# A change to a kernel

A Trainium2 kernel in Tile. Each change is traced through the code before it is run; then its result is given, and at the end why.

## The inputs

From the reference program:

~~~python
D_MODEL = 1024
BATCH = 1
SEQ = 1024
DEPTH = 1
D_MIX = D_MODEL
D_A = D_MIX // 2
D_B = D_MIX - D_A
N_HEADS_A = 8
HEAD_DIM_A = D_A // N_HEADS_A
N_GROUPS_B = 8
GROUP_DIM_B = D_B // N_GROUPS_B
CHUNK = 128
CONV_WIDTH = 31
D_IN = 2 * D_A + 2 * D_B
D_FF = -(-8 * D_MODEL // (3 * 256)) * 256
N_MOD = 6
EPS = 1e-6
kernel_name = "hybrid_sgu_conformer_conv_adaln_block"
_drawn_inputs = setup_inputs
def setup_inputs(seed: int = 0) -> dict:
    key = jax.random.key(seed)
    ks = jax.random.split(key, 24)
    f32 = jnp.float32
    nrm = lambda k, shape, s: jax.random.normal(k, shape, f32) * s
    L = DEPTH
    return {
        "x": jax.random.normal(ks[0], (BATCH, SEQ, D_MODEL), f32),
        "c": jax.random.normal(ks[1], (BATCH, D_MODEL), f32),
        "ada_w": nrm(ks[2], (L, D_MODEL, N_MOD * D_MODEL), D_MODEL ** -0.5),
        "ada_b": nrm(ks[3], (L, N_MOD * D_MODEL), 0.02),
        "norm1_g": 1.0 + nrm(ks[4], (L, D_MODEL), 0.05),
        "w_in": nrm(ks[5], (L, D_MODEL, D_IN), D_MODEL ** -0.5),
        "b_in": nrm(ks[6], (L, D_IN), 0.02),
        "a_ln_g": 1.0 + nrm(ks[7], (L, D_A), 0.05),
        "a_ln_b": nrm(ks[8], (L, D_A), 0.02),
        "a_spatial_w": nrm(ks[9], (L, N_HEADS_A, CHUNK, CHUNK), CHUNK ** -0.5),
        "a_spatial_b": 1.0 + nrm(ks[10], (L, N_HEADS_A, CHUNK), 0.1),
        "b_conv_w": nrm(ks[11], (L, CONV_WIDTH, D_B), CONV_WIDTH ** -0.5),
        "b_conv_b": nrm(ks[12], (L, D_B), 0.02),
        "b_gn_g": 1.0 + nrm(ks[13], (L, D_B), 0.05),
        "b_gn_b": nrm(ks[14], (L, D_B), 0.02),
        "out_norm_a_g": 1.0 + nrm(ks[15], (L, D_A), 0.05),
        "out_norm_b_g": 1.0 + nrm(ks[16], (L, D_B), 0.05),
        "w_out": nrm(ks[17], (L, D_MIX, D_MODEL), D_MIX ** -0.5),
        "norm2_g": 1.0 + nrm(ks[18], (L, D_MODEL), 0.05),
        "w_ffn_in": nrm(ks[19], (L, D_MODEL, 2 * D_FF), D_MODEL ** -0.5),
        "w_ffn_out": nrm(ks[20], (L, D_FF, D_MODEL), D_FF ** -0.5),
        "ada_f_w": nrm(ks[21], (D_MODEL, 2 * D_MODEL), D_MODEL ** -0.5),
        "ada_f_b": nrm(ks[22], (2 * D_MODEL,), 0.02),
        "norm_f_g": 1.0 + nrm(ks[23], (D_MODEL,), 0.05),
    }
def setup_inputs(seed=0):
    import zlib
    import numpy as np
    out = dict(_drawn_inputs(seed))
    spreads = {}
    factors = {'b_in': 6.08,
     'a_ln_g': 5.605,
     'a_ln_b': 31.421,
     'b_conv_b': 6.118,
     'b_gn_g': 2.796,
     'b_gn_b': 8.0,
     'out_norm_a_g': 3.285,
     'out_norm_b_g': 3.325,
     'a_spatial_b': 3.05,
     'norm2_g': 4.228,
     'ada_f_b': 2.718}
    for name, (base, spread) in spreads.items():
        noise = np.random.default_rng([zlib.crc32(name.encode()), seed]).standard_normal(out[name].shape)
        drawn = base * np.exp(spread * noise) if base else spread * noise
        out[name] = __import__('jax').numpy.asarray(drawn.astype(out[name].dtype))
    for name, factor in factors.items():
        out[name] = (out[name] * factor).astype(out[name].dtype)
    return out
~~~

## The kernel

This version passes the check below. Parts that the changes do not touch are left out, as marked.

~~~python
from contextlib import ExitStack, contextmanager, nullcontext
import concourse.bass as bass
import concourse.tile as tile
from concourse import mybir
from concourse._compat import with_exitstack
F32 = mybir.dt.float32
F32R = mybir.dt.float32r
BF16 = mybir.dt.bfloat16
AF = mybir.ActivationFunctionType
ALU = mybir.AluOpType
P = 128
S = 1024
D = 1024
KD = D // P
H = 512
DA = 512
NH = 8
CW = 31
HALO = CW - 1
DFF = 2816
NF = DFF // P
EPS = 1e-6
ROUNDS = (4, 4, 3)
N_ACT = 12
N_W = 8
N_RAW = 4
N_TMP = 5
N_EV = 10
N_AHEAD = 12
N_FILL = 8
N_POOL_TAPS = (6, 6)
SHIFT1, SCALE1, GATE1, SHIFT2, SCALE2, GATE2, SHIFTF, SCALEF = range(8)
_COLS = [
    ("ada_b", 64), ("norm1_g", 8), ("norm2_g", 8), ("norm_f_g", 8), ("b_in", 16),
    ("a_ln_g", 4), ("a_ln_b", 4), ("b_conv_b", 4), ("b_gn_g", 4), ("b_gn_b", 4),
    ("out_norm_a_g", 4), ("out_norm_b_g", 4), ("b_conv_w", 4 * CW),
    ("sel_tok", 4), ("sel_grp", 16), ("sel_hl", 1),
]
_OFF = {}
_n = 0
for _name, _w in _COLS:
    _OFF[_name] = _n
    _n += _w
NCOL = _n
def tile_order():
    n = N_AHEAD + N_FILL
    whole = {round(i * (NF - 1) / (NF - n - 1)): n + i for i in range(NF - n)}
    begun = iter(range(n))
    return [whole[i] if i in whole else next(begun) for i in range(NF)]
ENGINES = ("PE", "DVE", "Activation", "Pool", "SP")
SIGNAL = {"PE": 0.043, "DVE": 0.024, "Activation": 0.024, "Pool": 0.068, "SP": 0.05}
TABLES = ("Sqrt", "Silu", "Sigmoid", "Gelu")
TABLE_LOAD = 1.295
LOAD_WAIT, STORE_WAIT, LOAD_RATE, STORE_RATE = 2.05, 1.29, 350e3, 376e3
LOAD_GAP, STORE_GAP, TURN_GAP = 0.07, 0.24, 0.3
DMA_ISSUE = 0.44
DMA_AHEAD = 0.5
CLOCK_WINDOW = 3.4133
class Step:
    def __init__(self, ins, n):
        self.ins, self.n = ins, n
        self.engine = str(ins.engine).split(".")[-1]
        self.kind = type(ins).__name__[4:]
        self.reads = [operand(a) for a in ins.ins if getattr(a, "bass_ap", None) is not None]
        self.writes = [operand(a) for a in ins.outs if getattr(a, "bass_ap", None) is not None]
        self.before, self.after, self.slots = set(), [], []
        self.table = None
        if self.engine == "Activation":
            func = str(ins.func).split(".")[-1]
            self.table = func if func in TABLES else None
        self.dma = self.kind == "DMACopy"
        if self.dma:
            self.load = self.writes[0].space != bass.MemoryType.DRAM
            self.bytes = 4
            for _, count in ins.outs[0].bass_ap.ap:
                self.bytes *= count
        self.issue, self.finish, self.port = duration(self)
        self.partial = self.engine == "PE" and (self.reads[0].box[1] - self.reads[0].box[0] < P
                                                or self.reads[1].width < P)
class Operand:
    pass
def operand(a):
# ... lines 83 to 87 left out
    for _, count in ap.ap[1:]:
        o.width *= count
    o.f32 = str(ap.dtype).split(".")[-1] == "float32"
    (pitch, parts), rest = ap.ap[0], ap.ap[1:]
    p0 = ap.offset // pitch if pitch else 0
    f0 = ap.offset - p0 * pitch
    o.box = (p0, p0 + parts, f0, f0 + sum((count - 1) * step for step, count in rest if step > 0) + 1)
    return o
def meet(a, b):
    return a[0] < b[1] and b[0] < a[1] and a[2] < b[3] and b[2] < a[3]
def covers(a, b):
    return a[0] <= b[0] and a[1] >= b[1] and a[2] <= b[2] and a[3] >= b[3]
def duration(s):
    width = max([o.width for o in s.reads + s.writes] or [0])
    two_in = sum(o.space == "SB" for o in s.reads) >= 2
    if s.engine == "PE":
        n, m = s.writes[0].width, s.reads[1].width
        if not s.reads[0].f32:
            t = n / 512 * 0.2267
        else:
            k = s.reads[0].box[1] - s.reads[0].box[0]
            t = {128: 0.219, 32: 0.068}.get(m, 0.109 if k > 64 else 0.055) * n / 128
        return t, t + 0.176, 0
    if s.engine == "Activation":
        psum = any(o.space == bass.MemoryType.PSUM for o in s.reads)
        t = 0.238 + width * 0.0007 if psum else 0.2 + width * 0.00085
        return (t + 0.1, t + 0.105, 0) if len(s.writes) > 1 else (t - 0.097, t + 0.009, 0)
    if s.engine == "DVE":
        if s.kind in ("Memset", "BNStatsAggregate"):
            return 0.09, 0.18, 0
        if s.kind == "BNStats":
            return 0.61, 0.7, 0
        if s.kind == "Reciprocal":
            t = 0.95 if width >= 128 else 0.17
            return t - 0.08, t + 0.011, 0
        if s.kind == "TensorTensor":
            t, port = 0.138 + width * 0.00106, two_in
        elif s.ins.is_scalar_tensor_tensor:
            if len(s.writes) > 1:
                return 1.148, 1.238, 1.068
            t = 0.205 + width * 0.001055 if width >= 256 else 0.15 + width * 0.0015
            port = sum(o.space == "SB" for o in s.reads if o.width > 1 or width == 1) >= 2
        elif s.reads[0].space == "SB" and s.writes[0].space == "SB":
            t, port = 0.533 * width / 512, True
        else:
            t, port = 0.78, False
# ... lines 134 to 142 left out
class Graph:
    def __init__(self, instructions, edges, stacked, reusing):
        self.steps = []
        uses, live, tiles, order, bank = {}, {}, {}, {}, {}
        for ins in instructions:
            if not type(ins).__name__.startswith("Inst"):
                continue
            s = Step(ins, len(self.steps))
            for operands, written in ((s.reads, False), (s.writes, True)):
                for o in operands:
                    if not hasattr(o.tile, "tag"):
                        continue
                    if o.name not in live:
                        live[o.name], uses[o.name], tiles[o.name] = [], [], o.tile
                        if o.tile.tag and o.space != bass.MemoryType.DRAM:
                            order.setdefault(o.tile.tag, []).append(o.name)
                    kept = []
                    for other, wrote, box in live[o.name]:
# ... lines 161 to 177 left out
        for later, earlier in edges:
# ... lines 179 to 185 left out
        self.bufs = {tag: tiles[names[0]].tag_meta.bufs for tag, names in order.items()}
# ... lines 187 to 194 left out
        def layout(pools):
            places, base = [], 0
            for pool in pools:
                for tag in order:
                    if f"_{pool}_" in tag:
                        for k in range(self.bufs[tag]):
                            places.append((tag, k, base, base + size[tag]))
                            base += size[tag]
            return places
# ... lines 204 to 208 left out
    def __init__(self, graph):
        self.g = graph
        self.free = {tag: [None if (tag, k) in graph.reuse else (0.0, []) for k in range(bufs)]
                     for tag, bufs in graph.bufs.items()}
        self.holds = {tag: [None] * bufs for tag, bufs in graph.bufs.items()}
        self.next = dict.fromkeys(graph.order, 0)
        self.taken, self.released, self.left = {}, {}, {n: len(u) for n, u in graph.uses.items()}
        self.waits_for = {new: list(old) for new, old in graph.reuse.items()}
        self.in_use = sum(len(graph.order[tag]) for tag in graph.stacked)
        self.follows = []
    def earliest(self, tag):
        known = [k for k, f in enumerate(self.free[tag]) if f is not None]
        return min(known, key=lambda k: self.free[tag][k][0]) if known else None
    def blocked_on(self, step):
        t = 0.0
        for name in step.slots:
            tag = self.g.tag_of[name]
            if name in self.taken:
                t = max(t, self.taken[name][1])
            elif self.g.order[tag][self.next[tag]] != name or self.earliest(tag) is None:
                return tag, t
            else:
                t = max(t, self.free[tag][self.earliest(tag)][0])
        return None, t
# ... lines 233 to 246 left out
    def release(self, step, time):
        woken = []
        for name in step.slots:
            self.left[name] -= 1
            self.released[name] = max(self.released.get(name, 0.0), time)
            if not self.left[name]:
                tag = self.g.tag_of[name]
                self.free[tag][self.taken[name][0]] = self.released[name], [name]
                self.in_use -= tag in self.g.stacked
                woken.append(tag)
        return woken
# ... lines 258 to 271 left out
    def __init__(self, throttled=False):
        self.free = dict.fromkeys(ENGINES, 0.0)
        self.port = self.queue = 0.0
        self.last, self.partial = None, False
        self.throttled, self.active = throttled, {}
# ... lines 277 to 322 left out
    need, at = [len(s.before) for s in g.steps], [0.0] * count
# ... lines 324 to 327 left out
    def arrive(n):
        tag, t = slots.blocked_on(g.steps[n])
        if tag is not None:
            parked[tag].append(n)
            return
        heapq.heappush(waiting[g.steps[n].engine], (max(at[n], t), n))
    def wake(tags):
        for tag in tags:
            again, parked[tag] = parked[tag], []
            for n in again:
                arrive(n)
# ... lines 339 to 341 left out
    for _ in range(count):
# ... lines 343 to 373 left out
    before = [sorted(s.before) for s in g.steps]
    need, at, tail = [len(s.after) for s in g.steps], [0.0] * count, [0.0] * count
# ... lines 376 to 386 left out
    for _ in range(count):
# ... lines 388 to 407 left out
def fix_order(tc, edges, stacked, reusing, rounds=3):
# ... lines 409 to 411 left out
    for _ in range(rounds):
# ... lines 413 to 415 left out
    for steps in best[1].values():
        for earlier, later in zip(steps, steps[1:]):
            tc.add_manual_dep(later.ins, earlier.ins.name,
# ... lines 419 to 421 left out
def block_kernel(ctx: ExitStack, tc: tile.TileContext, xT, c, ada, cols, vbias, bs, wsp,
                 wv, wu, wk, wvg, wo, wf, wfo, wfl, cst, out):
    nc = tc.nc
    V, A, G, PE = nc.vector, nc.scalar, nc.gpsimd, nc.tensor
    edges = []
    @contextmanager
    def issue_after(ins):
        n = len(nc.cur_bb.bb.instructions)
        yield
        edges.extend((i.name, ins.name) for i in nc.cur_bb.bb.instructions[n:] if i.engine == ins.engine)
    const = ctx.enter_context(tc.tile_pool(name="const", bufs=1))
    sb = ctx.enter_context(tc.tile_pool(name="sb", bufs=1))
    ps = ctx.enter_context(tc.tile_pool(name="ps", bufs=3, space=bass.MemoryType.PSUM))
    hbm = ctx.enter_context(tc.tile_pool(name="hbm", bufs=1, space=bass.MemoryType.DRAM))
    stage = ExitStack()
    mid = stage.enter_context(tc.tile_pool(name="mid", bufs=1))
    front = stage.enter_context(tc.tile_pool(name="front", bufs=1))
    def mm_bank(name):
        return ps.tile([P, 512], F32, tag="mm", name=name)
    def cv_bank(name):
        return ps.tile([P, 512], F32, tag="cv", name=name, bufs=2)
    def gn_bank(name):
        return ps.tile([P, 512], F32, tag="gn", name=name, bufs=2)
    def nrm_bank(name):
        return ps.tile([P, 512], F32, tag="nrm", name=name, bufs=1)
    def act_tile(name, half=1):
        if half == 0:
            return sb.tile([P, 2, H], F32R, tag="act0", name=name, bufs=8)
        return mid.tile([P, 2, H], F32R, tag="act", name=name, bufs=N_ACT)
    def f32_tile(name):
        return mid.tile([P, 2 * H], F32, tag="act", name=name, bufs=N_ACT)
    def tmp(name, dt=F32):
        return front.tile([P, H], dt, tag="tmp", name=name, bufs=N_TMP)
    def hs(half):
        return slice(half * H, (half + 1) * H)
    c_row = sb.tile([P, D], F32, tag="raw", name="c_row", bufs=N_RAW)
    c_load = nc.sync.dma_start(c_row[0:1, :], c).ins
    colt = const.tile([P, NCOL], F32, name="colt")
    xs = [const.tile([P, S], F32, name=f"x{k}") for k in range(KD)]
    with issue_after(c_load):
        for k in range(KD):
            nc.sync.dma_start(xs[k][:, hs(0)], xT[k, :, hs(0)])
        nc.sync.dma_start(colt, cols)
    def col(name, i=0):
        o = _OFF[name] + i
        return colt[:, o:o + 1]
    ones = const.tile([P, 1], F32, name="ones")
    V.memset(ones, 1.0)
    epst = const.tile([P, 1], F32, name="epst")
    V.memset(epst, EPS)
    cact = const.tile([P, D], F32, name="cact")
    for h in range(2):
        cb = cv_bank(f"c{h}")
        PE.matmul(cb, ones[0:1].broadcast_to([1, P]), c_row[0:1, hs(h)], start=True, stop=True)
        silu = A.activation(cact[:, hs(h)], cb, AF.Silu).ins
    warm = const.tile([P, 1], F32, name="warm")
    with issue_after(silu):
        A.activation(warm, epst, AF.Sqrt)
    cond = const.tile([P, 64], F32, name="cond")
    ada_dma = {}
    def ada_cols(i, n=1, pool=False, dst=None):
        for j in range(i, i + n):
            raw = dst
            if raw is None:
                raw = sb.tile([P, D], F32, tag="raw", name=f"ada{j}", bufs=N_RAW)
            ada_dma[j] = nc.sync.dma_start(raw, ada[j])
            if pool:
                G.tensor_tensor(raw, raw, cact, op=ALU.mult)
                A.activation(raw, raw, AF.Copy, accum_out=cond[:, j:j + 1])
                continue
            V.scalar_tensor_tensor(raw, raw, 1.0, cact, op0=ALU.mult, op1=ALU.mult,
                                   accum_out=cond[:, j:j + 1])
    def ccol(m, k, n=1):
        return cond[:, m * 8 + k:m * 8 + k + n]
    def bcol(m, k, n=1):
        o = _OFF["ada_b"] + m * 8 + k
        return colt[:, o:o + n]
    def finish_shift(m, k, n):
        V.tensor_tensor(ccol(m, k, n), ccol(m, k, n), bcol(m, k, n), op=ALU.add)
    def finish_scale(m, gname, k, n):
        o = _OFF[gname] + k
        V.tensor_tensor(ccol(m, k, n), ccol(m, k, n), bcol(m, k, n), op=ALU.add)
        V.scalar_tensor_tensor(ccol(m, k, n), ccol(m, k, n), 1.0, colt[:, o:o + n],
                               op0=ALU.add, op1=ALU.mult)
    def weights(src, name, lo_eng, tag="w"):
        raw = sb.tile([P, 1024], F32, tag="raw", name=f"raw_{name}", bufs=N_RAW)
        nc.sync.dma_start(raw, src)
        pool, bufs = (sb, N_W) if tag == "w" else (mid, N_ACT)
        hi = pool.tile([P, 1024], F32R, tag=tag, name=f"wh_{name}", bufs=bufs)
        lo = pool.tile([P, 1024], F32R, tag=tag, name=f"wl_{name}", bufs=bufs)
        step_background()
        A.activation(hi, raw, AF.Copy)
        lo_eng.tensor_tensor(lo, raw, hi.bitcast(F32), op=ALU.subtract)
        return hi, lo
    background = []
    last = {}
    def step_background():
        if background:
            background.pop(0)()
    def flush_background():
        while background:
            step_background()
    def mm3(acc, st, mv, start, stop):
        (shi, slo), (mhi, mlo) = st, mv
        PE.matmul(acc, shi, mhi, start=start, stop=False)
        PE.matmul(acc, slo, mhi, start=False, stop=False)
        PE.matmul(acc, shi, mlo, start=False, stop=stop)
    def unit(w, k, width=128):
        return w[0][:, k * width:(k + 1) * width], w[1][:, k * width:(k + 1) * width]
    def full(a):
        return a[:, 0, :], a[:, 1, :]
    def modulated(half, k, r, m_shift, m_scale, name, pool_lo=False, keep=None):
        t = tmp(f"t_{name}")
        V.scalar_tensor_tensor(t, xs[k][:, hs(half)], ccol(m_scale, k), r,
                               op0=ALU.mult, op1=ALU.mult)
        h = act_tile(name, half)
        if pool_lo or keep is not None:
            A.activation(t, t, AF.Identity, bias=ccol(m_shift, k))
            A.activation(h[:, 0, :], t, AF.Copy)
            (G if pool_lo else V).tensor_tensor(h[:, 1, :], t, h[:, 0, :].bitcast(F32), op=ALU.subtract)
            if keep is not None:
                nc.sync.dma_start(keep, t)
            return h
        A.activation(h[:, 0, :], t, AF.Identity, bias=ccol(m_shift, k))
        last["modulated"] = V.scalar_tensor_tensor(
            h[:, 1, :], t, ccol(m_shift, k), h[:, 0, :].bitcast(F32),
            op0=ALU.add, op1=ALU.subtract).ins
        return h
    def rstd(srcs, n, name, groups, add_eng, copy=False, size=H, tmp=tmp, bank=None):
        bank = (bank or nrm_bank)(f"ssq_{name}")
        nq = size // P
        rows = slice(0, nq * 32)
        acc = bank[rows, 0:P]
        k = 0
        for g, count in enumerate(groups):
            run = None
            for _ in range(count):
                t = tmp(f"sq_{name}_{k}")[:, 0:size]
                A.activation(t, srcs[k], AF.Square)
                if run is None:
                    run = t
                else:
                    add_eng.tensor_tensor(run, run, t, op=ALU.add)
                k += 1
            for q in range(nq):
                PE.matmul(acc[q * 32:(q + 1) * 32], ones.broadcast_to([P, 32]), run[:, q * P:(q + 1) * P],
                          start=g == 0, stop=g == len(groups) - 1)
        rt = sb.tile([P, P], F32, tag="rt", name=f"rt_{name}", bufs=2)[rows]
        A.activation(rt, acc, AF.Sqrt, bias=epst[rows], scale=1.0 / n)
        V.reciprocal(rt, rt)
        for q in range(nq):
            last["rstd"] = PE.matmul(
                bank[:, q * P:(q + 1) * P], col("sel_tok", q)[rows].broadcast_to([nq * 32, P]),
                rt, start=True, stop=True).ins
        if not copy:
            return bank[:, 0:size]
        r = front.tile([P, H], F32, tag="s", name=f"r_{name}", bufs=4)
        A.activation(r, bank, AF.Copy)
        return bank[:, 0:size], r
    def x_half(half):
        return [xs[k][:, hs(half)] for k in range(KD)]
    ypad = [front.tile([P, HALO + S], F32, name=f"ypad{j}") for j in range(4)]
    for j in range(4):
        G.memset(ypad[j][:, 0:HALO], 0.0)
    def glu(j, half, pv, pg):
        sg = front.tile([P, H], F32, tag="vn", name=f"sg{j}_{half}", bufs=4)
        A.activation(sg, pg, AF.Sigmoid, bias=col("b_in", 12 + j))
        o = HALO + half * H
        V.scalar_tensor_tensor(ypad[j][:, o:o + H], pv, col("b_in", 8 + j), sg,
                               op0=ALU.add, op1=ALU.mult)
    wt = front.tile([P, NH, P], F32, name="wt")
    bst = front.tile([P, 4, P], F32, name="bst")
    vb = front.tile([P, DA], F32R, name="vb")
    vsel = front.tile([P, 1], F32R, name="vsel")
    cstt = front.tile([P, P + 64], F32, name="cstt")
    gcen, gind = cstt[:, 0:P], cstt[:, P:]
    def load_mixer_operands():
        nc.sync.dma_start(wt, wsp)
        G.affine_select(out=wt, in_=wt, compare_op=ALU.is_ge, fill=0.0, base=0,
                        pattern=[[0, NH], [1, P]], channel_multiplier=-1)
        for e in range(2):
            nc.sync.dma_start(bst[e * 64:(e + 1) * 64], bs[e].partition_broadcast(64))
        raw = tmp("vb_raw")
        nc.sync.dma_start(raw, vbias.partition_broadcast(P))
        A.activation(vb, raw, AF.Copy)
        V.tensor_tensor(vb[32:33], raw[32:33], vb[32:33].bitcast(F32), op=ALU.subtract)
        A.activation(vsel, col("sel_hl"), AF.Copy)
        nc.sync.dma_start(cstt, cst)
    def spatial_bias():
        for q in range(2):
            rs = mm_bank(f"rs{q}")
            PE.matmul(rs, ones.broadcast_to([P, P]), wt[:, 4 * q:4 * q + 4, :], start=True, stop=True)
            for hh in range(4):
                hd = 4 * q + hh
                e, hp = hd % 2, hd // 2
                rows = slice(e * 64, (e + 1) * 64)
                V.scalar_tensor_tensor(bst[rows, hp, :], rs[rows, hh * P:(hh + 1) * P],
                                       col("a_ln_b", hp)[rows], bst[rows, hp, :],
                                       op0=ALU.mult, op1=ALU.add)
    r1a_bank, r1a = rstd(x_half(0), D, "n1_0", (1,) * 8, None, True)
    h1 = [[None] * KD, [None] * KD]
    alloc = [cv_bank] * 2 + [gn_bank] * 2 + [mm_bank] * 3 + [nrm_bank]
    acc = {(j, vg): alloc[2 * j + vg](f"p{j}_{vg}") for j in range(4) for vg in range(2)}
    gain = const.tile([P, KD], F32, name="gain")
    V.scalar_tensor_tensor(gain, bcol(SCALE1, 0, KD), 1.0, colt[:, _OFF["norm1_g"]:_OFF["norm1_g"] + KD],
                           op0=ALU.add, op1=ALU.mult)
    for k in range(KD):
        for m, g in ((SCALE1, 0), (SHIFT1, 1)):
            ada_cols(m * 8 + k, dst=ypad[(2 * k + g) % 4][:, HALO:HALO + D])
        w_k = weights(wk[k], f"k{k}", V)
        A.activation(ccol(SCALE1, k), ccol(SCALE1, k), AF.Identity, bias=gain[:, k:k + 1], scale=col("norm1_g", k))
        A.activation(ccol(SHIFT1, k), ccol(SHIFT1, k), AF.Identity, bias=bcol(SHIFT1, k))
        t = tmp(f"t_h1_0_{k}")
        V.tensor_tensor(t, xs[k][:, hs(0)], r1a_bank if k == 0 else r1a, op=ALU.mult)
        h = h1[0][k] = act_tile(f"h1_0_{k}", 0)
        A.activation(h[:, 0, :], t, AF.Identity, bias=ccol(SHIFT1, k), scale=ccol(SCALE1, k))
        A.activation(t, t, AF.Identity, bias=ccol(SHIFT1, k), scale=ccol(SCALE1, k))
        V.tensor_tensor(h[:, 1, :], t, h[:, 0, :].bitcast(F32), op=ALU.subtract)
        for j in range(4):
            for vg in range(2):
                mm3(acc[j, vg], unit(w_k, 4 * vg + j), full(h), k == 0, k == KD - 1)
    first_phase_loaded = ada_dma[SHIFT1 * 8 + KD - 1].ins
    for j in range(4):
        glu(j, 0, acc[j, 0], acc[j, 1])
    def vg_proj(half, js, after=None, split=0):
        for j in js:
            pr = []
            for vg in range(2):
                w = weights(wvg[2 * j + vg], f"vg{half}{vg}_{j}", G)
                b = mm_bank(f"p{half}{vg}_{j}")
                for k in range(KD):
                    late = after is not None and vg * KD + k >= split
                    with nullcontext():
                        mm3(b, unit(w, k), full(h1[half][k]), k == 0, k == KD - 1)
                pr.append(b)
            glu(j, half, *pr)
    vn = [None, None]
    vw = []
    def v_proj(half, between=None):
        mv = const.tile([P, 4, 2], F32, name=f"mv{half}")
        sd = const.tile([P, 4], F32, name=f"sd{half}")
        vn[half] = [front.tile([P, H], F32, tag="vn", name=f"vn{half}_{i}", bufs=4) for i in range(4)]
        if not vw:
            vw.extend(weights(wv[i], f"v_{i}", G) for i in range(4))
        for tch in range(4):
# ... lines 667 to 675 left out
            st = front.tile([P, 6], F32, tag="bn", name=f"bn{half}_{tch}", bufs=4)
# ... lines 677 to 688 left out
    def ya_part(half, j):
        return ya[half][j // 2][:, hs(j % 2)]
    uw = []
    def u_proj(half):
        ya[half] = [f32_tile(f"ya{half}_{i}") for i in range(2)]
        for j in range(4):
            if half == 0:
                uw.append(weights(wu[j], f"u_{j}", G))
            pu = mm_bank(f"pu{half}_{j}")
            for k in range(KD):
                mm3(pu, unit(uw[j], k), full(h1[half][k]), k == 0, k == KD - 1)
            A.activation(ya_part(half, j), pu, AF.Gelu, bias=col("b_in", j))
# ... lines 701 to 715 left out
    def branch_out(half, srcs, gname, name, ssq_groups, add_eng, lo_eng):
        r = rstd(srcs, DA, name, ssq_groups, add_eng)
        res = []
        for j in range(4):
            t = tmp(f"yn_{name}_{j}")
            V.scalar_tensor_tensor(t, srcs[j], col(gname, j), r, op0=ALU.mult, op1=ALU.mult)
            a = act_tile(f"y_{name}_{j}", half)
            A.activation(a[:, 0, :], t, AF.Copy)
            lo_eng.tensor_tensor(a[:, 1, :], t, a[:, 0, :].bitcast(F32), op=ALU.subtract)
            res.append(a)
        return res
    def a_out(half):
        return branch_out(half, [ya_part(half, j) for j in range(4)],
                          "out_norm_a_g", f"a{half}", (4,), G, G)
    conv_s = [None, None]
    def conv(half, jp, n_pool):
        if jp == 0:
            conv_s[half] = [front.tile([P, H], F32, tag="s", name=f"s{half}_{j}", bufs=4)
                            for j in range(4)]
        conv_pair(half, jp, n_pool, conv_s[half])
    def b_out(half):
        return branch_out(half, conv_s[half], "out_norm_b_g", f"b{half}",
                          (2, 2) if half == 0 else (4,), G, V)
    def conv_pair(half, jp, n_pool, s):
        o = half * H
        js = (2 * jp, 2 * jp + 1)
        accs = {j: cv_bank(f"cv{half}_{j}") for j in js}
        def tap_ops(j, tap):
            return ypad[j][:, o + tap:o + tap + H], col("b_conv_w", j * CW + tap)
        for tap in range(n_pool):
            for j in js:
                src, wc = tap_ops(j, tap)
                if tap == 0:
                    A.activation(s[j], src, AF.Identity, bias=col("b_conv_b", j), scale=wc)
                    continue
                prod = front.tile([P, H], F32, tag="ctmp", name=f"cp{half}_{j}_{tap}", bufs=2)
                A.activation(prod, src, AF.Copy, scale=wc)
                G.tensor_tensor(s[j], s[j], prod, op=ALU.add)
        for tap in range(n_pool, CW):
            for j in js:
                src, wc = tap_ops(j, tap)
                if tap > n_pool:
                    V.scalar_tensor_tensor(accs[j], src, wc, accs[j],
                                           op0=ALU.mult, op1=ALU.add)
                elif n_pool:
                    V.tensor_scalar(accs[j], src, wc, None, op0=ALU.mult)
                else:
                    V.tensor_scalar(accs[j], src, wc, col("b_conv_b", j),
                                    op0=ALU.mult, op1=ALU.add)
        for j in js:
            if n_pool:
                V.tensor_tensor(s[j], s[j], accs[j], op=ALU.add)
            else:
                A.activation(s[j], accs[j], AF.Copy)
        with tc.high_priority():
            group_norm(half, jp, js, s)
    def group_norm(half, jp, js, s):
        sqs = {}
        bank = {j: gn_bank(f"gn{half}_{j}") for j in js}
        b0, b1 = (bank[j] for j in js)
        for j in js:
            PE.matmul(bank[j], gcen, s[j], start=True, stop=True)
        for j in js:
            sqs[j] = front.tile([P, H], F32, tag="ctmp", name=f"gsq{half}_{j}", bufs=2)
            A.activation(sqs[j], bank[j], AF.Square)
            A.activation(s[j], bank[j], AF.Copy)
        for i, j in enumerate(js):
            for q in range(4):
                PE.matmul(b0[q * 32:(q + 1) * 32, 0:P], gind[:, 32 * i:32 * i + 32],
                          sqs[j][:, q * P:(q + 1) * P], start=i == 0, stop=i == 1)
        sd = sb.tile([P, P], F32, tag="rt", name=f"gsd{half}_{jp}", bufs=2)
        A.activation(sd, b0[:, 0:P], AF.Sqrt, bias=epst[:, 0:1])
        V.reciprocal(sd, sd)
        for i, (j, b) in enumerate(zip(js, (b1, b0))):
            for q in range(4):
                for g in range(2):
                    PE.matmul(b[g * 64:(g + 1) * 64, q * P:(q + 1) * P],
                              col("sel_grp", 8 * i + 2 * q + g).broadcast_to([P, 64]), sd,
                              start=True, stop=True)
            V.tensor_tensor(s[j], s[j], b, op=ALU.mult)
            A.activation(s[j], s[j], AF.Silu, bias=col("b_gn_b", j), scale=col("b_gn_g", j))
    def w_out(half, yl):
        for ns in ((0, 1, 2), (3, 4), (5, 6), (7,)):
            ws = {n: weights(wo[n], f"o{half}_{n}", G if half == 0 else V) for n in ns}
            banks = {n: mm_bank(f"po{half}_{n}") for n in ns}
            for part in range(2):
                for n in ns:
                    for k in range(4 * part, 4 * part + 4):
                        mm3(banks[n], unit(ws[n], k), full(yl[k]), k == 0, k == KD - 1)
            for n in ns:
                V.scalar_tensor_tensor(xs[n][:, hs(half)], banks[n], ccol(GATE1, n),
                                       xs[n][:, hs(half)], op0=ALU.mult, op1=ALU.add)
    def split(dst, src, lo_eng):
        A.activation(dst[:, 0, :], src, AF.Copy)
        lo_eng.tensor_tensor(dst[:, 1, :], src, dst[:, 0, :].bitcast(F32), op=ALU.subtract)
    def product(bank, w_units, movs, first, cols=slice(0, H)):
        n = len(movs)
        for p, ((shi, slo), mv) in enumerate(zip(w_units, movs)):
            mhi, mlo = full(mv)
            for i, (s, m) in enumerate(((shi, mhi), (slo, mhi), (shi, mlo))):
                last_mm = PE.matmul(bank[:, cols], s, m[:, cols], start=first and p == 0 and i == 0,
                                    stop=p == n - 1 and i == 2, skip_group_check=True)
        return last_mm.ins
    h2_0 = [hbm.tile([P, H], F32, name=f"h2_0_{k}") for k in range(KD)]
    x_mid = [hbm.tile([P, S], F32, name=f"x_mid{k}") for k in range(KD)]
    ahead = [hbm.tile([P, S], F32, name=f"ahead{f}") for f in range(NF)]
    def ahead_quad(f, h2, keep):
        w = weights(wf[2 * f + 1], f"a{f}", G)
        for m in range(2):
            bank = mm_bank(f"ah{m}_{f}")
            product(bank, [unit(w, 4 * m + p) for p in range(4)], h2[4 * m:4 * m + 4], True)
            if m == 0:
                A.activation(keep[0], bank, AF.Copy)
            else:
                V.tensor_tensor(keep[1], bank, keep[0], op=ALU.add)
            nc.sync.dma_start(ahead[f][:, hs(m)], keep[m])
    background += [lambda i=i: ada_cols(GATE1 * 8 + i) for i in range(8)]
    with nullcontext():
        for k in range(KD):
            nc.sync.dma_start(xs[k][:, hs(1)], xT[k, :, hs(1)])
        u_proj(0)
        load_mixer_operands()
    with tc.high_priority():
        r1b = rstd(x_half(1), D, "n1_1", (1,) * 8, G)
    for k in range(KD):
        h1[1][k] = modulated(1, k, r1b, SHIFT1, SCALE1, f"h1_1_{k}", True)
    u_proj(1)
    spatial_bias()
# ... lines 844 to 853 left out
    vg_proj(1, (0, 1, 2))
    w_out(0, ya0 + yb0)
    flush_background()
    finish_shift(SHIFT2, 0, 8)
    finish_scale(SCALE2, "norm2_g", 0, 8)
    with tc.high_priority():
        r2 = rstd(x_half(0), D, "n2_0", (6, 1, 1), G)
        r2_ready = last["rstd"]
        h2 = [modulated(0, k, r2, SHIFT2, SCALE2, f"h2_0_{k}", keep=h2_0[k]) for k in range(KD)]
    vg_proj(1, (3,), r2_ready, 12)
    for f in range(N_AHEAD):
        ahead_quad(f, h2, [front.tile([P, H], F32, tag="vn", name=f"ahead{m}_{f}", bufs=4)
                           for m in range(2)])
        if f == 3:
            ya1 = a_out(1)
    conv(1, 0, 0)
    conv(1, 1, 0)
    y1 = ya1 + b_out(1)
    for k in range(KD):
        nc.sync.dma_start(x_mid[k][:, hs(0)], xs[k][:, hs(0)])
    w_out(1, y1)
    for k in range(KD):
        nc.sync.dma_start(x_mid[k][:, hs(1)], xs[k][:, hs(1)])
    r2 = rstd(x_half(1), D, "n2_1", (2, 2, 2, 2), V)
    stage.close()
    ffn = ctx.enter_context(tc.tile_pool(name="ffn", bufs=1, reuse_waits="tile"))
    MOVING = {5: "m5", 6: "m6", 7: "m7", 4: "m4", 3: "m3"}
    def moving_tile(m, name):
        if m in MOVING:
            return ffn.tile([P, 2, H], F32R, tag=MOVING[m], name=name, bufs=4)
        return sb.tile([P, 2, H], F32R, tag="act0", name=name, bufs=8)
    def ev(name):
        return ffn.tile([P, H], F32, tag="ev", name=name, bufs=N_EV)
    def stationary(name, srcs, width, spare=None, kept={}):
        raw = []
        for i, src in enumerate(srcs):
            if spare is None:
                r = sb.tile([P, 2, width], F32, tag="raw", name=f"raw_{name}_{i}", bufs=N_RAW)
            else:
                r = spare[i].rearrange("p (a b) -> p a b", a=2)
            nc.sync.dma_start(r, src)
            raw.append(r)
        step_background()
        (a11, a12), (a21, a22) = ((r[:, 0, :], r[:, 1, :]) for r in raw)
        s3 = ffn.tile([P, H], F32, tag="s3", name=f"s3_{name}", bufs=2)[:, 0:width]
        src = {1: a11, 2: a12, 3: a12, 4: a22, 5: a21, 6: a11, 7: s3}
        res, summed = {}, []
        def put(*products):
            for m in products:
                if m in (5, 6) and not summed:
                    summed.append(m)
                    V.tensor_tensor(s3, a11, a21, op=ALU.subtract)
                    V.tensor_tensor(a21, a21, a22, op=ALU.add)
                if m == 6:
                    V.tensor_tensor(a11, a21, a11, op=ALU.subtract)
                if m == 3:
                    V.tensor_tensor(a12, a12, a11, op=ALU.subtract)
                if m in kept:
                    w = moving_tile(kept[m], f"w_{name}_{m}")[:, :, 0:width]
                else:
                    w = sb.tile([P, 2, H], F32R, tag="w", name=f"w_{name}_{m}", bufs=N_W)[:, :, 0:width]
                split(w, src[m], V)
                res[m] = [unit((w[:, 0, :], w[:, 1, :]), p) for p in range(width // P)]
        return res, put
    for f in range(N_AHEAD, N_AHEAD + N_FILL):
        t = ffn.tile([P, 2, H], F32, tag="m3", name=f"ahead_{f}", bufs=4)
# ... lines 920 to 922 left out
    for p in range(4):
# ... lines 924 to 929 left out
        res = {1: h2[p], 2: h2[4 + p]}
        def put(m, src):
            res[m] = moving_tile(m, f"h2_{p}_{m}")
            split(res[m], src, G if m in (4, 3) else V)
        V.tensor_tensor(b11, b12, b11, op=ALU.subtract)
        put(5, b11)
        G.tensor_tensor(b12, b22, b12, op=ALU.subtract)
        V.tensor_tensor(b11, b22, b11, op=ALU.subtract)
# ... lines 938 to 944 left out
    acts = [{m: hbm.tile([P, H], F32, name=f"acts{i}_{m}") for m in range(1, 8)} for i in range(NF // 2)]
    pair = {}
    def moved(i, m, t):
        nc.sync.dma_start(acts[i][m], t)
# ... lines 949 to 965 left out
    def last_columns(*cols):
        for i in cols:
            ada_cols(GATE2 * 8 + i, dst=xs[(5, 1)[i % 2]])
# ... lines 969 to 971 left out
    def run(bank, st, m, first):
        product(bank, st[m], [v[m] for v in mov], first)
# ... lines 974 to 1000 left out
        def snapshot(dst):
            if full7:
                A.activation(dst, b_bank, AF.Copy)
            else:
                V.tensor_tensor(dst, b_bank, s1, op=ALU.add)
# ... lines 1006 to 1016 left out
        V.tensor_tensor(g1, c_bank, g1, op=ALU.add)
# ... lines 1018 to 1028 left out
        V.tensor_tensor(u2, c_bank, u2, op=ALU.add)
# ... lines 1030 to 1040 left out
    sums, squares_in, norm_banks = {}, [0, 0, 0], {}
    def to_partitions(i, t):
        part = pieces[i]
        nq = (part.stop - part.start) // P
        for q in range(nq):
            PE.matmul(norm_banks[i][q * 32:(q + 1) * 32, 0:P], ones.broadcast_to([P, 32]),
                      t[:, q * P:(q + 1) * P], start=squares_in[i] == 0, stop=False, skip_group_check=True)
        squares_in[i] += 1
    def square(k, half, cols=None, late=False):
        part = cols or (slice(0, H) if half == 0 else slice(H, S))
# ... lines 1051 to 1061 left out
    def early_sums(half):
        for i, p in enumerate(pieces):
            if (p.start >= H) == (half == 1):
                to_partitions(i, sums[half][:, p.start - half * H:p.stop - half * H])
    def norm(i):
        bank, part = norm_banks[i], pieces[i]
        nq = (part.stop - part.start) // P
        rows = slice(0, nq * 32)
        rt = sb.tile([P, P], F32, tag="rt", name=f"rt_nf{i}", bufs=2)[rows]
        A.activation(rt, bank[rows, 0:P], AF.Sqrt, bias=epst[rows], scale=1.0 / D)
        V.reciprocal(rt, rt)
        for q in range(nq):
            PE.matmul(bank[:, q * P:(q + 1) * P], col("sel_tok", q)[rows].broadcast_to([nq * 32, P]),
                      rt, start=True, stop=True)
    def output(i, tiles=range(KD), by_pool=()):
        bank, part = norm_banks[i], pieces[i]
# ... lines 1078 to 1095 left out
    DESTS = {1: (0, 0), 2: (0, 0), 5: (4, 1), 7: (4, 1), 6: (0, 1), 3: (0, 1), 4: (4, 0)}
    KEPT = {1: {5: 5, 3: 6}, 2: {5: 7, 3: 4}, 3: {5: 3, 3: 1}}
    f0 = 0
    for r, pairs in enumerate(ROUNDS):
# ... lines 1100 to 1110 left out
        st, b_banks, c_banks = {}, {}, {}
        def step(n, m, cols=slice(0, H)):
            if m == 1:
                b_banks[n] = mm_bank(f"B{r}_{n}")
# ... lines 1115 to 1124 left out
        def begin_out(n):
            st[n], put = stationary(f"d{r}_{n}", [src_w[base + i].rearrange("p (a b) -> p a b", a=2)
                                                  for i in (n, n + 4)], pairs * P,
                                    kept=KEPT.get(n, {}) if last_round else {})
            put(*((1, 5, 6, 2, 7, 4, 3) if n == 0 or not last_round else (1, 2, 6, 7, 4, 5, 3)))
# ... lines 1130 to 1158 left out
    with issue_after(last_ins):
# ... lines 1160 to 1163 left out
        norm_banks[1], norm_banks[2] = gn_bank("ssq_nf1"), mm_bank("ssq_nf2")
        square(2, 1, late=True)
        early_sums(1)
        step(3, 5)
        square(7, 1, late=True)
        output(0, (0, 1, 2, 4), by_pool=())
        for part in pieces[1:]:
            step(3, 3, slice(part.start - H, part.stop - H))
            square(3, 1, part, late=True)
    with tc.high_priority():
        norm(1)
# ... lines 1175 to 1177 left out
    output(2)
    fix_order(tc, edges, ("mid", "front"), "ffn", 3)
def kernel(x, c, ada_w, ada_b, norm1_g, w_in, b_in, a_ln_g, a_ln_b, a_spatial_w, a_spatial_b,
           b_conv_w, b_conv_b, b_gn_g, b_gn_b, out_norm_a_g, out_norm_b_g, w_out, norm2_g,
           w_ffn_in, w_ffn_out, ada_f_w, ada_f_b, norm_f_g):
    import numpy as np
    import concourse.bacc as _bacc
    from concourse.bass_utils import run_bass_kernel_spmd as _run
    def arr(a):
        return np.asarray(a)
    def units(w):
        k, n = w.shape
        return w.reshape(k // P, P, n // P, P).transpose(2, 1, 0, 3).reshape(n // P, P, k)
    def pcol(v):
        return arr(v).reshape(-1, P).T
    w_in0, ffn0 = arr(w_in)[0], arr(w_ffn_in)[0]
    vg = units(w_in0[:, 1024:]).reshape(2, 4, P, D).transpose(1, 0, 2, 3).reshape(8, P, D)
    ff = units(ffn0).reshape(2, NF, P, D).transpose(1, 0, 2, 3).reshape(2 * NF, P, D)
    cw = arr(b_conv_w)[0].reshape(CW, 4, P).transpose(2, 1, 0).reshape(P, 4 * CW)
    colv = dict(ada_b=np.concatenate([pcol(arr(ada_b)[0]), pcol(ada_f_b)], axis=1),
                norm1_g=pcol(norm1_g), norm2_g=pcol(norm2_g), norm_f_g=pcol(norm_f_g),
                b_in=pcol(b_in), a_ln_g=pcol(a_ln_g), a_ln_b=pcol(a_ln_b),
                b_conv_b=pcol(b_conv_b), b_gn_g=pcol(b_gn_g), b_gn_b=pcol(b_gn_b),
                out_norm_a_g=pcol(out_norm_a_g), out_norm_b_g=pcol(out_norm_b_g), b_conv_w=cw)
    down, f0 = [], 0
    w_down, order = arr(w_ffn_out)[0].reshape(NF, P, D), tile_order()
    for m in ROUNDS:
        blk = w_down[order[f0:f0 + 2 * m:2] + order[f0 + 1:f0 + 2 * m:2]].reshape(2 * m, P, KD, P)
        down.append(blk.transpose(2, 1, 0, 3).reshape(KD, P, 2 * m * P))
        f0 += 2 * m
    wfo, wfl = np.concatenate(down[:-1], axis=0), down[-1]
    part = np.arange(P)
    same = (part[:, None] // 64 == part[None, :] // 64) / 64.0
    gind = np.zeros((P, 2, 32))
    sel_grp = np.zeros((P, 2, 4, 2))
    for i in range(2):
        for g in range(2):
            gind[part // 64 == g, i, 2 * i + g] = 1.0 / 64
            for q in range(4):
                sel_grp[32 * q + 2 * i + g, i, q, g] = 1.0
    colv.update(sel_tok=part[:, None] == 32 * np.arange(4)[None, :], sel_grp=sel_grp.reshape(P, 16),
                sel_hl=((part == 0) | (part == 32))[:, None])
    cst = np.concatenate([np.eye(P) - same, gind.reshape(P, 64)], axis=1).astype(np.float32)
    arrays = dict(
        xT=arr(x)[0].T.reshape(KD, P, S),
        c=arr(c),
        ada=np.concatenate([arr(ada_w)[0].T, arr(ada_f_w).T], axis=0).reshape(64, P, D),
        cols=np.concatenate([colv[n] for n, _ in _COLS], axis=1).astype(np.float32),
        vbias=arr(b_in)[0, 512:1024],
        bs=arr(a_spatial_b)[0].reshape(4, 2, P).transpose(1, 0, 2),
        wsp=arr(a_spatial_w)[0].transpose(2, 0, 1),
        wv=w_in0[:, 512:1024].reshape(4, 2, P, DA).transpose(0, 2, 1, 3).reshape(4, P, 2 * DA),
        wu=units(w_in0[:, :512]),
        wk=w_in0[:, 1024:].reshape(KD, P, D),
        wvg=vg,
        wo=units(arr(w_out)[0]),
        wf=ff,
        wfo=wfo,
        wfl=wfl,
        cst=cst,
    )
    arrays = {k: np.ascontiguousarray(v) for k, v in arrays.items()}
    nc = _bacc.Bacc("TRN2", target_bir_lowering=False, num_devices=1,
                    dynamic_dma_scratch_size=1024)
    args = [nc.dram_tensor(k, v.shape, mybir.dt.from_np(v.dtype), kind="ExternalInput").ap()
            for k, v in arrays.items()]
    args.append(nc.dram_tensor("out", (2 * KD, P, H), F32, kind="ExternalOutput").ap())
    with tile.TileContext(nc, schedule_with_timeline_sim=True) as tc:
        block_kernel(tc, *args)
    r = _run(nc, [arrays], core_ids=[0])
    o = r.results[0]["out"]
    o = np.concatenate([o[:KD], o[KD:].reshape(2, KD // 2, P, 2, H // 2).transpose(1, 3, 2, 0, 4).reshape(KD, P, H)],
                       axis=2)
    return np.ascontiguousarray(o.reshape(D, S).T).reshape(1, S, D)
~~~

## The check

Each version is built for the chip and then run in the instruction-level simulator with its race detector on. The run must end, and the outputs must be finite and agree with the reference within bounds. A version can fail by a data race, a semaphore race, a deadlock, NaN or inf, wrong values, a read of memory that it has not written, or a refusal by the build. The simulator fills memory that was never written with NaN and refuses most reads of bytes that still belong to an earlier tile. Tile gives a tile its slot at its first write; tiles of one tag take their slots in the order in which the code first writes them, while other ready work may be reordered; a deadlock over slots is found when the kernel is built.

## Change 1, to the kernel above

~~~diff
--- before.py
+++ after.py
@@ -34,7 +34,7 @@
     ("ada_b", 64), ("norm1_g", 8), ("norm2_g", 8), ("norm_f_g", 8), ("b_in", 16),
     ("a_ln_g", 4), ("a_ln_b", 4), ("b_conv_b", 4), ("b_gn_g", 4), ("b_gn_b", 4),
     ("out_norm_a_g", 4), ("out_norm_b_g", 4), ("b_conv_w", 4 * CW),
-    ("sel_tok", 4), ("sel_grp", 16), ("sel_hl", 1),
+    ("sel_tok", 4), ("sel_hl", 1),
 ]
 _OFF = {}
 _n = 0
@@ -103,7 +103,7 @@
     if s.engine == "PE":
         n, m = s.writes[0].width, s.reads[1].width
         if not s.reads[0].f32:
-            t = n / 512 * 0.2267
+            t = n / 512 * 0.2267 if n > P else 0.067
         else:
             k = s.reads[0].box[1] - s.reads[0].box[0]
             t = {128: 0.219, 32: 0.068}.get(m, 0.109 if k > 64 else 0.055) * n / 128
@@ -478,6 +478,12 @@
     with issue_after(silu):
         A.activation(warm, epst, AF.Sqrt)
     cond = const.tile([P, 64], F32, name="cond")
+    def halves(src, rows, name):
+        t = tmp(name, F32R)
+        hi, lo = t[rows, 0:P], t[rows, P:2 * P]
+        A.activation(hi, src, AF.Copy)
+        V.tensor_tensor(lo, src, hi.bitcast(F32), op=ALU.subtract)
+        return hi, lo
     ada_dma = {}
     def ada_cols(i, n=1, pool=False, dst=None):
         for j in range(i, i + n):
@@ -569,10 +575,17 @@
         rt = sb.tile([P, P], F32, tag="rt", name=f"rt_{name}", bufs=2)[rows]
         A.activation(rt, acc, AF.Sqrt, bias=epst[rows], scale=1.0 / n)
         V.reciprocal(rt, rt)
-        for q in range(nq):
-            last["rstd"] = PE.matmul(
-                bank[:, q * P:(q + 1) * P], col("sel_tok", q)[rows].broadcast_to([nq * 32, P]),
-                rt, start=True, stop=True).ins
+        if copy:
+            for q in range(nq):
+                PE.matmul(bank[:, q * P:(q + 1) * P], col("sel_tok", q)[rows].broadcast_to([nq * 32, P]),
+                          rt, start=True, stop=True)
+        else:
+            parts = halves(rt, rows, f"rh_{name}")
+            for q in range(nq):
+                for i, part in enumerate(parts):
+                    last["rstd"] = PE.matmul(
+                        bank[:, q * P:(q + 1) * P], sel[rows, q:q + 1].broadcast_to([nq * 32, P]),
+                        part, start=i == 0, stop=i == 1).ins
         if not copy:
             return bank[:, 0:size]
         r = front.tile([P, H], F32, tag="s", name=f"r_{name}", bufs=4)
@@ -592,9 +605,12 @@
     wt = front.tile([P, NH, P], F32, name="wt")
     bst = front.tile([P, 4, P], F32, name="bst")
     vb = front.tile([P, DA], F32R, name="vb")
-    vsel = front.tile([P, 1], F32R, name="vsel")
-    cstt = front.tile([P, P + 64], F32, name="cstt")
-    gcen, gind = cstt[:, 0:P], cstt[:, P:]
+    cstt = front.tile([P, P + 34], F32, name="cstt")
+    gcen = cstt[:, 0:P]
+    picks = front.tile([P, 2 * P + 5], F32R, name="picks")
+    sel, vsel = picks[:, 2 * P:2 * P + 4], picks[:, 2 * P + 4:]
+    def gind(i):
+        return cstt[:, P + 2 - 2 * i:P + 34 - 2 * i]
     def load_mixer_operands():
         nc.sync.dma_start(wt, wsp)
         G.affine_select(out=wt, in_=wt, compare_op=ALU.is_ge, fill=0.0, base=0,
@@ -605,8 +621,11 @@
         nc.sync.dma_start(raw, vbias.partition_broadcast(P))
         A.activation(vb, raw, AF.Copy)
         V.tensor_tensor(vb[32:33], raw[32:33], vb[32:33].bitcast(F32), op=ALU.subtract)
-        A.activation(vsel, col("sel_hl"), AF.Copy)
-        nc.sync.dma_start(cstt, cst)
+        A.activation(picks[:, 2 * P:], colt[:, _OFF["sel_tok"]:_OFF["sel_tok"] + 5], AF.Copy)
+        nc.sync.dma_start(cstt, cst[:, 0:P + 34])
+        raw = tmp("spread_raw")
+        nc.sync.dma_start(raw[:, 0:2 * P], cst[:, P + 34:])
+        A.activation(picks[:, 0:2 * P], raw[:, 0:2 * P], AF.Copy)
     def spatial_bias():
         for q in range(2):
             rs = mm_bank(f"rs{q}")
@@ -781,17 +800,18 @@
             A.activation(s[j], bank[j], AF.Copy)
         for i, j in enumerate(js):
             for q in range(4):
-                PE.matmul(b0[q * 32:(q + 1) * 32, 0:P], gind[:, 32 * i:32 * i + 32],
+                PE.matmul(b0[q * 32:(q + 1) * 32, 0:P], gind(i),
                           sqs[j][:, q * P:(q + 1) * P], start=i == 0, stop=i == 1)
         sd = sb.tile([P, P], F32, tag="rt", name=f"gsd{half}_{jp}", bufs=2)
         A.activation(sd, b0[:, 0:P], AF.Sqrt, bias=epst[:, 0:1])
         V.reciprocal(sd, sd)
+        parts = halves(sd, slice(0, P), f"gsh{half}_{jp}")
         for i, (j, b) in enumerate(zip(js, (b1, b0))):
             for q in range(4):
-                for g in range(2):
-                    PE.matmul(b[g * 64:(g + 1) * 64, q * P:(q + 1) * P],
-                              col("sel_grp", 8 * i + 2 * q + g).broadcast_to([P, 64]), sd,
-                              start=True, stop=True)
+                rows = slice(32 * q, 32 * q + 32)
+                for p, part in enumerate(parts):
+                    PE.matmul(b[:, q * P:(q + 1) * P], picks[rows, i * P:(i + 1) * P], part[rows],
+                              start=p == 0, stop=p == 1)
             V.tensor_tensor(s[j], s[j], b, op=ALU.mult)
             A.activation(s[j], s[j], AF.Silu, bias=col("b_gn_b", j), scale=col("b_gn_g", j))
     def w_out(half, yl):
@@ -1208,16 +1228,15 @@
     wfo, wfl = np.concatenate(down[:-1], axis=0), down[-1]
     part = np.arange(P)
     same = (part[:, None] // 64 == part[None, :] // 64) / 64.0
-    gind = np.zeros((P, 2, 32))
-    sel_grp = np.zeros((P, 2, 4, 2))
+    gind = np.zeros((P, 34))
+    spread = np.zeros((P, 2, P))
     for i in range(2):
         for g in range(2):
-            gind[part // 64 == g, i, 2 * i + g] = 1.0 / 64
-            for q in range(4):
-                sel_grp[32 * q + 2 * i + g, i, q, g] = 1.0
-    colv.update(sel_tok=part[:, None] == 32 * np.arange(4)[None, :], sel_grp=sel_grp.reshape(P, 16),
+            gind[part // 64 == g, 2 + g] = 1.0 / 64
+            spread[2 * i + g::32, i, 64 * g:64 * g + 64] = 1.0
+    colv.update(sel_tok=part[:, None] == 32 * np.arange(4)[None, :],
                 sel_hl=((part == 0) | (part == 32))[:, None])
-    cst = np.concatenate([np.eye(P) - same, gind.reshape(P, 64)], axis=1).astype(np.float32)
+    cst = np.concatenate([np.eye(P) - same, gind, spread.reshape(P, 2 * P)], axis=1).astype(np.float32)
     arrays = dict(
         xT=arr(x)[0].T.reshape(KD, P, S),
         c=arr(c),
~~~

### Trace

1. Hunks in order.
- `_COLS`: `sel_grp` leaves; `sel_hl` now follows `sel_tok` directly in `colt`.
- `duration`: cost of narrow non-fp32 matmuls; timing model only.
- `halves`: an F32R tile of tag `tmp` (5 slots), hi in columns 0:128, lo in 128:256.
- `rstd`: `copy=True` keeps the fp32 broadcast; otherwise two accumulating F32R matmuls per q with `sel`, in the `nrm` bank.
- Tiles: `cstt` shrinks to 162 columns; `picks` [128, 261] F32R is new; `gind(i)` is a sliding window.
- `load_mixer_operands`: writes `picks`, loads `cstt`, takes one more `tmp` tile.
- `group_norm`: `gind(i)`; the broadcast becomes 32-row matmuls into `b0`/`b1` (tag `gn`).
- Host: new `gind`, `spread`, `cst`.

2. Is `picks` written before it is read? `A.activation(picks[:, 2 * P:], colt[:, _OFF["sel_tok"]:_OFF["sel_tok"] + 5], AF.Copy)` fills columns 256:261 from four `sel_tok` columns and `sel_hl`, now adjacent. Columns 0:256 come from `raw[:, 0:2 * P]`, loaded from `cst[:, P + 34:]`; `cst` is 128+34+256 = 418 wide, so 256 columns remain. The only `rstd` traced before `load_mixer_operands()` is `n1_0` with `copy=True`, which reads `colt`. `n1_1` comes after the load. `vsel` is column 260. Every read has an earlier writer.

3. Does `gind(i)` select as before? The host sets gind column 2+g to 1/64 for group g. `gind(0)` is cstt 130:162, gind columns 2..33, so groups land at local 0 and 1. `gind(1)` is 128:160, gind columns 0..31, groups at local 2 and 3. Both equal the old position `2 * i + g`.

4. Does `spread` give the right value? `spread[2 * i + g::32, i, 64 * g:64 * g + 64] = 1.0`. For chunk q the stationary is rows 32q..32q+31, 128 columns; output partition m in group g receives `part[32q + 2i + g]`, the row the old `sel_grp` picked. The other rows of `sd` hold 1/sqrt(eps) = 1000, finite, times 0. Hi plus lo restores the value, and the 0/1 selectors are exact. The arithmetic matches.

5. Accumulation bits. The Trainium skill ("PSUM — Partial Sum Buffer") states that a first matmul clears the bits of the whole bank on the quadrants written. In both new loops each q runs `start` (p=0) then the accumulate (p=1) before the next q's `start`. q=0 is complete when q=1 clears bits; data remain. Matmuls complete in program order, and all write one tile. No group is open across another's start. The overwrite of `acc` or `b0[:, 0:P]` follows the Sqrt read through `rt`/`sd` → `halves` → matmul.

6. Operand legality. In `rstd`, stationary `sel[...]` and moving `part` are both F32R, on rows 0:128, output partitions 0:128; the stride-0 stationary changes dtype only, and the Trainium skill does not say whether a broadcast F32R stationary is restricted. `hi` is written by ScalarE and `lo` by VectorE, the pattern of `split`. In `halves` both VectorE inputs start at partition 0. In `group_norm`, stationary and moving both start at 32q = 0, 32, 64, 96, which matches the allowed tile positions. No printed line shows a refusal.

7. Slots of tag `tmp`. In `rstd` the `sq_` tiles are released once the summing matmuls read them; `rh_` needs a slot only after the reciprocal, which depends on those matmuls, so slots free up. `rh_` is released by the broadcast matmuls, before `t_h1_1_k` or `yn_` can use `r`. In `group_norm`, `gsh` follows earlier `tmp` tiles in code order and is released by matmuls that need only `picks` and the bank. `spread_raw` waits on `vb_raw` order only. The last `rstd` (`n2_1`) is traced before `stage.close()`, so `front` is still open. No cycle appears in the printed lines; `fix_order` and `v_proj` are partly left out. SBUF: `cstt` −120 B, `colt` −64 B, `vsel` gone, `picks` +1044 B; under 1 KiB net, and the total cannot be formed.

8. Neighbours on TensorE in the new `group_norm` loop. For i=0, bank `b1`: (q0,p0), (q0,p1) use row tile 0, then (q1,p0), (q1,p1) row tile 32, then 64, then 96. Each writes `b[:, q * P:(q + 1) * P]`: all 128 partitions, 128 fp32 columns, in the same 2 KiB bank, since `gn_bank` is one [128, 512] tile. The old loop contracted over all 128 rows and had no row tiling. What orders (q0,p1) against (q1,p0)? They write disjoint columns 0:128 and 128:256, and both read `parts` and `picks`, ready before either. No data dependency exists between them. Tile gives two TensorE instructions queue order only, which does not suffice across row tiles writing one bank. The Trainium skill ("TensorE: Matmul & The Clock Gate") states that matmuls of different row groups run concurrently, starting about 4 ns apart. The PSUM page adds that different row tiles cannot access one bank at once, that software must synchronise them, and that such writes into one bank × quadrant raise the collision error at 4 or more columns. Here all four quadrants are shared, at 128 columns. No wait, manual semaphore or separate bank stands between them; the manual edges of `fix_order` fix issue order on the queue. The suspicion leads to a bank collision, repeated for i=1 on `b0` and in all four `group_norm` calls.

9. Do the other partial matmuls share the fault? `acc[q * 32:(q + 1) * 32]` and `b0[q * 32:(q + 1) * 32, 0:P]` are column tiles with K=128 on different quadrants, which is allowed. The `rstd` broadcast uses rows 0:128, one row tile throughout.

10. Weighing. Values, initialisation, accumulation bits and slots close. The one fault found is certain by construction: four row tiles write one PSUM bank with queue order only, first met in the first `group_norm` of half 0. A build refusal of an F32R operand or a small space overflow would come earlier but has no support in the printed lines. The forecast is a PSUM bank conflict between TensorE writes, reported as a data race.

Verdict before the run: it fails with a data race (chance of passing: 17 in 100).

### Result

The version failed with a data race.

~~~text
PsumBankConflict: PSUM bank conflict (core 0): PE WRITE(gn0_1_1240) and the earlier PE WRITE(gn0_1_1240) both use PSUM bank 3, partitions 0-31, and nothing orders them: the earlier instruction is PE instruction #628 and engine PE is only synchronized with PE instructions through #577. PSUM collision: two Tensor Engine matmuls from different row tiles (stationary operands at SBUF partitions 0 and 32, tiling mode 32x128) write the same PSUM bank quadrant (partitions 0-127 and 0-127) without ordering. The PE array runs different row tiles of one tiling mode concurrently; on trn2 this is NRT error 1004 (PSUM_COLLISION) at 4 or more fp32 columns per matmul and silently wrong sums at 1-2 columns.
Prior Instruction I-1264 :  PE Matmult wait:S[DVE_49]>=177 out=[dt.float32@gn0_1_1240_set:[[512, 128], [1, 128]]] in=[dt.float32r@gsh0_0_1260_set+128:[[512, 32], [1, 128]], dt.float32r@picks_118_set:[[261, 32], [1, 128]]] start_tensor_calc=False stop_tensor_calc=True tile_size=(32, 128) tile_position=(0, 0) 
Current Instruction I-1265 :  PE Matmult out=[dt.float32@gn0_1_1240_set+128:[[512, 128], [1, 128]]] in=[dt.float32r@gsh0_0_1260_set+16384:[[512, 32], [1, 128]], dt.float32r@picks_118_set+8352:[[261, 32], [1, 128]]] start_tensor_calc=True stop_tensor_calc=False tile_size=(32, 128) tile_position=(32, 0) 
~~~

## Trying a fix

Step 8 found this fault. I-1264 at `tile_position=(0, 0)` and I-1265 at `(32, 0)` are the q=0 and q=1 matmuls on `gn0_1`, both in PSUM bank 3. The contraction must span all 128 rows, with the moving operand masked per quadrant; the `rstd` matmuls already do.

~~~diff
--- before.py
+++ after.py
@@ -35,5 +35,5 @@
     ("a_ln_g", 4), ("a_ln_b", 4), ("b_conv_b", 4), ("b_gn_g", 4), ("b_gn_b", 4),
     ("out_norm_a_g", 4), ("out_norm_b_g", 4), ("b_conv_w", 4 * CW),
-    ("sel_tok", 4), ("sel_hl", 1),
+    ("sel_tok", 4), ("sel_hl", 1), ("sel_row", 4),
 ]
 _OFF = {}
@@ -806,11 +806,13 @@
         A.activation(sd, b0[:, 0:P], AF.Sqrt, bias=epst[:, 0:1])
         V.reciprocal(sd, sd)
-        parts = halves(sd, slice(0, P), f"gsh{half}_{jp}")
+        parts = [tmp(f"gsh{half}_{jp}", F32R), tmp(f"gsl{half}_{jp}", F32R)]
+        for q in range(4):
+            hi, lo = (t[:, q * P:(q + 1) * P] for t in parts)
+            A.activation(hi, sd, AF.Copy, scale=col("sel_row", q))
+            V.scalar_tensor_tensor(lo, sd, col("sel_row", q), hi.bitcast(F32),
+                                   op0=ALU.mult, op1=ALU.subtract)
         for i, (j, b) in enumerate(zip(js, (b1, b0))):
-            for q in range(4):
-                rows = slice(32 * q, 32 * q + 32)
-                for p, part in enumerate(parts):
-                    PE.matmul(b[:, q * P:(q + 1) * P], picks[rows, i * P:(i + 1) * P], part[rows],
-                              start=p == 0, stop=p == 1)
+            for p, part in enumerate(parts):
+                PE.matmul(b, picks[:, i * P:(i + 1) * P], part, start=p == 0, stop=p == 1)
             V.tensor_tensor(s[j], s[j], b, op=ALU.mult)
             A.activation(s[j], s[j], AF.Silu, bias=col("b_gn_b", j), scale=col("b_gn_g", j))
@@ -1236,5 +1238,6 @@
             spread[2 * i + g::32, i, 64 * g:64 * g + 64] = 1.0
     colv.update(sel_tok=part[:, None] == 32 * np.arange(4)[None, :],
-                sel_hl=((part == 0) | (part == 32))[:, None])
+                sel_hl=((part == 0) | (part == 32))[:, None],
+                sel_row=part[:, None] // 32 == np.arange(4)[None, :])
     cst = np.concatenate([np.eye(P) - same, gind, spread.reshape(P, 2 * P)], axis=1).astype(np.float32)
     arrays = dict(
~~~

Each column block of the moving tiles keeps only its own 32 rows, so one 128-row stationary serves all four chunks and no row tiles remain. All 512 columns of both tiles are written. `colt` grows by 16 bytes per partition, and each `group_norm` takes two `tmp` slots of five instead of one. The main risks are that slot pressure under `fix_order`, whose text is partly left out, and a tight SBUF total; neither shows a definite fault. Chance of passing: 82 in 100.

The patched version was refused by the build.

~~~text
ValueError: Not enough space for pool "front" with 56.3125 kb per partition, max_allocated=0 in MemoryType.SB. There was 56.28125 kb per partition left
  Pool allocated at kernel.py:438
  line 1268, in kernel: block_kernel(tc, *args)
~~~

### A second try, on top of the first

The first try's cause is not refuted: the build stopped before any simulation, so its patch fell short on space. Pool `front` asks for 56.3125 kb and 56.28125 kb are left, a gap of 32 bytes. Before the first patch `_COLS` summed to 261 columns, 1044 bytes; `sel_row` made it 265, 1060 bytes. With tiles padded to 32 bytes, as the gap suggests, `colt` went from 1056 to 1088 bytes. The line that set it off is the `("sel_row", 4)` entry. A repair can hold the four fp32 columns without a new 32-byte step. `picks`, also 261 wide, has room for three. `cstt` is 162 wide, 648 bytes padded to 672, so 166 columns, 664 bytes, still fit. It is loaded before any `group_norm` and already serves `gcen` and `gind` there.

~~~diff
--- before.py
+++ after.py
@@ -35,5 +35,5 @@
     ("a_ln_g", 4), ("a_ln_b", 4), ("b_conv_b", 4), ("b_gn_g", 4), ("b_gn_b", 4),
     ("out_norm_a_g", 4), ("out_norm_b_g", 4), ("b_conv_w", 4 * CW),
-    ("sel_tok", 4), ("sel_hl", 1), ("sel_row", 4),
+    ("sel_tok", 4), ("sel_hl", 1),
 ]
 _OFF = {}
@@ -606,5 +606,5 @@
     bst = front.tile([P, 4, P], F32, name="bst")
     vb = front.tile([P, DA], F32R, name="vb")
-    cstt = front.tile([P, P + 34], F32, name="cstt")
+    cstt = front.tile([P, P + 38], F32, name="cstt")
     gcen = cstt[:, 0:P]
     picks = front.tile([P, 2 * P + 5], F32R, name="picks")
@@ -623,7 +623,7 @@
         V.tensor_tensor(vb[32:33], raw[32:33], vb[32:33].bitcast(F32), op=ALU.subtract)
         A.activation(picks[:, 2 * P:], colt[:, _OFF["sel_tok"]:_OFF["sel_tok"] + 5], AF.Copy)
-        nc.sync.dma_start(cstt, cst[:, 0:P + 34])
+        nc.sync.dma_start(cstt, cst[:, 0:P + 38])
         raw = tmp("spread_raw")
-        nc.sync.dma_start(raw[:, 0:2 * P], cst[:, P + 34:])
+        nc.sync.dma_start(raw[:, 0:2 * P], cst[:, P + 38:])
         A.activation(picks[:, 0:2 * P], raw[:, 0:2 * P], AF.Copy)
     def spatial_bias():
@@ -809,6 +809,7 @@
         for q in range(4):
             hi, lo = (t[:, q * P:(q + 1) * P] for t in parts)
-            A.activation(hi, sd, AF.Copy, scale=col("sel_row", q))
-            V.scalar_tensor_tensor(lo, sd, col("sel_row", q), hi.bitcast(F32),
+            own = cstt[:, P + 34 + q:P + 35 + q]
+            A.activation(hi, sd, AF.Copy, scale=own)
+            V.scalar_tensor_tensor(lo, sd, own, hi.bitcast(F32),
                                    op0=ALU.mult, op1=ALU.subtract)
         for i, (j, b) in enumerate(zip(js, (b1, b0))):
@@ -1238,7 +1239,7 @@
             spread[2 * i + g::32, i, 64 * g:64 * g + 64] = 1.0
     colv.update(sel_tok=part[:, None] == 32 * np.arange(4)[None, :],
-                sel_hl=((part == 0) | (part == 32))[:, None],
-                sel_row=part[:, None] // 32 == np.arange(4)[None, :])
-    cst = np.concatenate([np.eye(P) - same, gind, spread.reshape(P, 2 * P)], axis=1).astype(np.float32)
+                sel_hl=((part == 0) | (part == 32))[:, None])
+    sel_row = part[:, None] // 32 == np.arange(4)[None, :]
+    cst = np.concatenate([np.eye(P) - same, gind, sel_row, spread.reshape(P, 2 * P)], axis=1).astype(np.float32)
     arrays = dict(
         xT=arr(x)[0].T.reshape(KD, P, S),
~~~

`colt` returns to 1056 padded bytes and `cstt` stays at 672, so under 32-byte padding `front` asks for 56.3125 kb and finds exactly that. The masks sit in columns 162 to 165, and `cst` widens to 422 with `spread` in its last 256. The row tiles are still gone. Among what remains untested are the second `tmp` slot per `group_norm` and the masked products, which the refusal hid; their reads all have earlier writers. Chance of passing: 87 in 100.

The patched version passed the check.

The run confirms the space arithmetic and that no fault the check looks for is left; the patched version was not run on a chip. The patch cures the fault: no row tiles remain. It gives up one more `tmp` slot per `group_norm`, and eight 128-column mask operations replace the two of `halves`. In the first cause, "masked per quadrant; the `rstd` matmuls already do" holds only for the 128 rows: `rstd` selects through the stationary `sel`. "Must" is too strong, since a masked stationary would also do, and so would a PSUM bank of its own for each row tile.

## Why change 1 failed

The deciding rule comes from the Trainium skill ("PSUM — Partial Sum Buffer"): different row tiles may not access one bank at once, and software must synchronise them. A chip would raise error 1004 as well at this width, so the harm is real.

Before the change the `sel_grp` loop contracted over all 128 rows; its two values of g were column tiles on different quadrants, so no second row tile existed.

The second fault was space alone: a pool has to fit in what the earlier pools leave per partition, counted in padded tiles.

The trace in hindsight. Step 8 decided it, naming (q0,p1) against (q1,p0) on `b1`, the pair reported. One statement in step 7 is false: "`spread_raw` waits on `vb_raw` order only". It also needs one of the 5 `tmp` slots released by an earlier tile such as a `t_h1_0` tile. Step 4's "The other rows of `sd` hold 1/sqrt(eps) = 1000" is too broad: in each 32-row block the three unpicked rows among the first four hold other statistics, and only the remaining 28 hold 1000; its conclusion stands, since all are multiplied by 0. Step 5's "q=0 is complete when q=1 clears bits" holds in `rstd` but not in the new `group_norm` loop: its row tiles can run concurrently, so the `start` of q=1 may clear the bits of the bank while the accumulating matmul of q=0 is still in flight.

The counts hold: 418 columns, 130:162 and 128:160, 1044 − 120 − 64 − 4 = 856 B. Step 7 left the space total open; the refusal of the first patch shows that change 1 had left `front` no further 32-byte step. Step 7 rested partly on the left-out `fix_order` and `v_proj`; "all four `group_norm` calls" in step 8 rested on half-0 calls that are left out. The failing version built and ran as far as I-1265, and the patched version ran to its end, which settles slot cycles and the builder's acceptance of the broadcast F32R stationary in `rstd`; that operand on a chip is not run.

To carry over. When a change slices a matmul's stationary and moving operands to blocks of fewer than 128 partitions at different start partitions, check whether two row tiles that no wait separates write the same PSUM bank and quadrant. Disjoint columns and TensorE queue order do not separate them.
